# Reschedule the stream work around the second differential-attention phase: earlier key transposes, an earlier band-query load, and stream normalisation and the second output-weight split moved into the output-projection loop

A Trainium2 kernel in raw Bass, reviewed for correctness before it was run.

## The reference

~~~python
import math
import jax, jax.numpy as jnp
from jax import lax
import numpy as np
D_MODEL = 1024
BATCH = 1
SEQ = 1024
DEPTH = 1
DEC_BATCH = 8
DEC_SEQ = 16
PAST_LEN = 512
CHUNK = 64
HEAD_DIM = 64
A_HEADS = 8
A_KV_HEADS = 2
A_GROUP = A_HEADS // A_KV_HEADS
WINDOW = 128
WINDOW_CHUNKS = WINDOW // CHUNK
B_HEADS = 4
B_VDIM = 2 * HEAD_DIM
N_MEM = 256
X_HEADS = 4
X_HEAD_DIM = D_MODEL // X_HEADS
D_FF = 4 * D_MODEL
ROPE_THETA = 10000.0
EPS = 1e-6
Q_BLOCK = 128
A_Q = A_HEADS * HEAD_DIM
A_KV = A_KV_HEADS * HEAD_DIM
B_QK = B_HEADS * 2 * HEAD_DIM
B_V = B_HEADS * B_VDIM
D_IN = A_Q + 2 * A_KV + 2 * B_QK + B_V
D_MIX = A_Q + B_V
kernel_name = "hybrid_swa_sink_diffattn_stream_step"
def rmsnorm(x, g):
    xf = x.astype(jnp.float32)
    y = xf * lax.rsqrt(jnp.mean(xf * xf, axis=-1, keepdims=True) + EPS) * g.astype(jnp.float32)
    return y.astype(x.dtype)
def rope(x, pos):
    d = x.shape[-1]
    half = d // 2
    inv = ROPE_THETA ** (-jnp.arange(half, dtype=jnp.float32) * 2.0 / d)
    ang = pos.astype(jnp.float32)[:, None] * inv[None, :]
    shape = (ang.shape[0],) + (1,) * (x.ndim - 3) + (half,)
    cos = jnp.cos(ang).reshape(shape)
    sin = jnp.sin(ang).reshape(shape)
    xf = x.astype(jnp.float32)
    x1, x2 = xf[..., :half], xf[..., half:]
    return jnp.concatenate([x1 * cos - x2 * sin, x2 * cos + x1 * sin], axis=-1).astype(x.dtype)
def project(xn, w_in, pos):
    b, s = xn.shape[:2]
    p = xn @ w_in
    cuts = [A_Q, A_Q + A_KV, A_Q + 2 * A_KV, A_Q + 2 * A_KV + B_QK, A_Q + 2 * A_KV + 2 * B_QK]
    qa, ka, va, qb, kb, vb = jnp.split(p, cuts, axis=-1)
    qa = rope(qa.reshape(b, s, A_HEADS, HEAD_DIM), pos)
    ka = rope(ka.reshape(b, s, A_KV_HEADS, HEAD_DIM), pos)
    va = va.reshape(b, s, A_KV_HEADS, HEAD_DIM)
    qb = rope(qb.reshape(b, s, B_HEADS, 2, HEAD_DIM), pos)
    kb = rope(kb.reshape(b, s, B_HEADS, 2, HEAD_DIM), pos)
    vb = vb.reshape(b, s, B_HEADS, B_VDIM)
    return qa, ka, va, qb, kb, vb
def swa_core(q, k, v, mask, sink):
    s = jnp.einsum('bnqkgd,bnskd->bnkgqs', q, k).astype(jnp.float32) * (HEAD_DIM ** -0.5)
    s = jnp.where(mask[None, :, None, None], s, -jnp.inf)
    sk = sink.astype(jnp.float32)[None, None, :, :, None, None]
    m = jnp.maximum(jnp.max(s, axis=-1, keepdims=True), sk)
    p = jnp.exp(s - m)
    denom = jnp.sum(p, axis=-1, keepdims=True) + jnp.exp(sk - m)
    w = (p / denom).astype(v.dtype)
    return jnp.einsum('bnkgqs,bnskd->bnqkgd', w, v)
def swa_prompt(qa, ka, va, sink):
    b, s = qa.shape[:2]
    nc = s // CHUNK
    qc = qa.reshape(b, nc, CHUNK, A_KV_HEADS, A_GROUP, HEAD_DIM)
    padw = ((0, 0), (WINDOW_CHUNKS, 0), (0, 0), (0, 0), (0, 0))
    kp = jnp.pad(ka.reshape(b, nc, CHUNK, A_KV_HEADS, HEAD_DIM), padw)
    vp = jnp.pad(va.reshape(b, nc, CHUNK, A_KV_HEADS, HEAD_DIM), padw)
    kband = jnp.concatenate([kp[:, j:j + nc] for j in range(WINDOW_CHUNKS + 1)], axis=2)
    vband = jnp.concatenate([vp[:, j:j + nc] for j in range(WINDOW_CHUNKS + 1)], axis=2)
    jchunk = jnp.arange((WINDOW_CHUNKS + 1) * CHUNK) // CHUNK
    valid = (jnp.arange(nc)[:, None] - WINDOW_CHUNKS + jchunk[None, :]) >= 0
    mask = jnp.broadcast_to(valid[:, None, :], (nc, CHUNK, valid.shape[1]))
    o = swa_core(qc, kband, vband, mask, sink.reshape(A_KV_HEADS, A_GROUP))
    return o.reshape(b, s, A_Q)
def swa_sample(qa, ka, va, ck, cv, sink):
    b, q = qa.shape[:2]
    k_all = jnp.concatenate([ck, ka], axis=1)
    v_all = jnp.concatenate([cv, va], axis=1)
    mask = jnp.ones((1, q, k_all.shape[1]), dtype=bool)
    o = swa_core(qa.reshape(b, 1, q, A_KV_HEADS, A_GROUP, HEAD_DIM), k_all[:, None], v_all[:, None],
                 mask, sink.reshape(A_KV_HEADS, A_GROUP))
    return o.reshape(b, q, A_Q), k_all[:, -WINDOW:], v_all[:, -WINDOW:]
def diff_core(q, k, v, mask, lam):
    s = jnp.einsum('bqhcd,bkhcd->bhcqk', q, k).astype(jnp.float32) * (HEAD_DIM ** -0.5)
    s = jnp.where(mask, s, -jnp.inf)
    p = jax.nn.softmax(s, axis=-1)
    a = p[:, :, 0] - lam * p[:, :, 1]
    return jnp.einsum('bhqk,bkhe->bqhe', a.astype(v.dtype), v)
def diff_prompt(qb, kb, vb, lam):
    b, s = qb.shape[:2]
    nqb = s // Q_BLOCK
    qblk = jnp.moveaxis(qb.reshape(b, nqb, Q_BLOCK, B_HEADS, 2, HEAD_DIM), 1, 0)
    kchunk = jnp.arange(s) // CHUNK
    def blk(args):
        i, qi = args
        qchunk = (i * Q_BLOCK + jnp.arange(Q_BLOCK)) // CHUNK
        mask = kchunk[None, :] <= qchunk[:, None]
        return diff_core(qi, kb, vb, mask, lam)
    o = lax.map(blk, (jnp.arange(nqb), qblk))
    return jnp.moveaxis(o, 0, 1).reshape(b, s, B_HEADS, B_VDIM)
def diff_sample(qb, kb, vb, ck, cv, lam):
    k_all = jnp.concatenate([ck, kb], axis=1)
    v_all = jnp.concatenate([cv, vb], axis=1)
    mask = jnp.ones((qb.shape[1], k_all.shape[1]), dtype=bool)
    return diff_core(qb, k_all, v_all, mask, lam)
def mem_kv(mem, g_mem, w_xkv):
    b, n = mem.shape[:2]
    kv = (rmsnorm(mem, g_mem) @ w_xkv).reshape(b, n, 2, X_HEADS, X_HEAD_DIM)
    return kv[:, :, 0], kv[:, :, 1]
def cross_attn(hn, mk, mv, w_xq, w_xo):
    b, s = hn.shape[:2]
    q = (hn @ w_xq).reshape(b, s, X_HEADS, X_HEAD_DIM)
    sc = jnp.einsum('bqhd,bkhd->bhqk', q, mk).astype(jnp.float32) * (X_HEAD_DIM ** -0.5)
    p = jax.nn.softmax(sc, axis=-1).astype(mv.dtype)
    o = jnp.einsum('bhqk,bkhd->bqhd', p, mv).reshape(b, s, D_MODEL)
    return o @ w_xo
def sq_relu_mlp(hn, w_up, w_down):
    return jnp.square(jax.nn.relu(hn @ w_up)) @ w_down
def setup_inputs(seed: int = 0) -> dict:
    key = jax.random.key(seed)
    ks = jax.random.split(key, 32)
    f32 = jnp.float32
    nrm = lambda k, shape, scale: jax.random.normal(k, shape, f32) * scale
    gain = lambda k, shape: 1.0 + 0.02 * jax.random.normal(k, shape, f32)
    return {
        "x_prompt": nrm(ks[0], (BATCH, SEQ, D_MODEL), 1.0),
        "x_sample": nrm(ks[1], (DEC_BATCH, DEC_SEQ, D_MODEL), 1.0),
        "cache_swa_k": nrm(ks[2], (DEPTH, DEC_BATCH, WINDOW, A_KV_HEADS, HEAD_DIM), 1.0),
        "cache_swa_v": nrm(ks[3], (DEPTH, DEC_BATCH, WINDOW, A_KV_HEADS, HEAD_DIM), 1.0),
        "cache_diff_k": nrm(ks[4], (DEPTH, DEC_BATCH, PAST_LEN, B_HEADS, 2, HEAD_DIM), 1.0),
        "cache_diff_v": nrm(ks[5], (DEPTH, DEC_BATCH, PAST_LEN, B_HEADS, B_VDIM), 1.0),
        "cache_mem_k": nrm(ks[6], (DEPTH, DEC_BATCH, N_MEM, X_HEADS, X_HEAD_DIM), 1.0),
        "cache_mem_v": nrm(ks[7], (DEPTH, DEC_BATCH, N_MEM, X_HEADS, X_HEAD_DIM), 1.0),
        "mem_prompt": nrm(ks[8], (BATCH, N_MEM, D_MODEL), 1.0),
        "g_attn": gain(ks[9], (DEPTH, D_MODEL)),
        "w_in": nrm(ks[10], (DEPTH, D_MODEL, D_IN), D_MODEL ** -0.5),
        "a_sinks": nrm(ks[11], (DEPTH, A_HEADS), 1.0),
        "lam_q1": nrm(ks[12], (DEPTH, HEAD_DIM), 0.1),
        "lam_k1": nrm(ks[13], (DEPTH, HEAD_DIM), 0.1),
        "lam_q2": nrm(ks[14], (DEPTH, HEAD_DIM), 0.1),
        "lam_k2": nrm(ks[15], (DEPTH, HEAD_DIM), 0.1),
        "g_subln": gain(ks[16], (DEPTH, B_VDIM)),
        "w_out": nrm(ks[17], (DEPTH, D_MIX, D_MODEL), D_MIX ** -0.5),
        "g_mem": gain(ks[18], (DEPTH, D_MODEL)),
        "w_xkv": nrm(ks[19], (DEPTH, D_MODEL, 2 * D_MODEL), D_MODEL ** -0.5),
        "g_cross": gain(ks[20], (DEPTH, D_MODEL)),
        "w_xq": nrm(ks[21], (DEPTH, D_MODEL, D_MODEL), D_MODEL ** -0.5),
        "w_xo": nrm(ks[22], (DEPTH, D_MODEL, D_MODEL), D_MODEL ** -0.5),
        "g_mlp": gain(ks[23], (DEPTH, D_MODEL)),
        "w_up": nrm(ks[24], (DEPTH, D_MODEL, D_FF), D_MODEL ** -0.5),
        "w_down": nrm(ks[25], (DEPTH, D_FF, D_MODEL), D_FF ** -0.5),
        "g_final": gain(ks[26], (D_MODEL,)),
    }
def reference(x_prompt, x_sample, cache_swa_k, cache_swa_v, cache_diff_k, cache_diff_v, cache_mem_k, cache_mem_v,
              mem_prompt, g_attn, w_in, a_sinks, lam_q1, lam_k1, lam_q2, lam_k2, g_subln, w_out, g_mem, w_xkv,
              g_cross, w_xq, w_xo, g_mlp, w_up, w_down, g_final):
    f32 = jnp.float32
    pos_p = jnp.arange(x_prompt.shape[1])
    pos_s = PAST_LEN + jnp.arange(x_sample.shape[1])
    hp, hs = x_prompt, x_sample
    p_swa_k, p_swa_v, p_diff_k, p_diff_v, p_mem_k, p_mem_v = [], [], [], [], [], []
    s_swa_k, s_swa_v, s_diff_k, s_diff_v = [], [], [], []
    for l in range(DEPTH):
        lam_init = 0.8 - 0.6 * math.exp(-0.3 * l)
        lam = (jnp.exp(jnp.sum(lam_q1[l].astype(f32) * lam_k1[l].astype(f32)))
               - jnp.exp(jnp.sum(lam_q2[l].astype(f32) * lam_k2[l].astype(f32))) + lam_init)
        qa, ka, va, qb, kb, vb = project(rmsnorm(hp, g_attn[l]), w_in[l], pos_p)
        oa = swa_prompt(qa, ka, va, a_sinks[l])
        ob = rmsnorm(diff_prompt(qb, kb, vb, lam), g_subln[l]) * (1.0 - lam_init)
        ob = ob.reshape(hp.shape[0], hp.shape[1], B_V)
        hp = hp + jnp.concatenate([oa, ob], axis=-1) @ w_out[l]
        mk, mv = mem_kv(mem_prompt, g_mem[l], w_xkv[l])
        hp = hp + cross_attn(rmsnorm(hp, g_cross[l]), mk, mv, w_xq[l], w_xo[l])
        hp = hp + sq_relu_mlp(rmsnorm(hp, g_mlp[l]), w_up[l], w_down[l])
        p_swa_k.append(ka[:, -WINDOW:]); p_swa_v.append(va[:, -WINDOW:])
        p_diff_k.append(kb); p_diff_v.append(vb)
        p_mem_k.append(mk); p_mem_v.append(mv)
        qa, ka, va, qb, kb, vb = project(rmsnorm(hs, g_attn[l]), w_in[l], pos_s)
        oa, nk, nv = swa_sample(qa, ka, va, cache_swa_k[l], cache_swa_v[l], a_sinks[l])
        ob = rmsnorm(diff_sample(qb, kb, vb, cache_diff_k[l], cache_diff_v[l], lam), g_subln[l]) * (1.0 - lam_init)
        ob = ob.reshape(hs.shape[0], hs.shape[1], B_V)
        hs = hs + jnp.concatenate([oa, ob], axis=-1) @ w_out[l]
        hs = hs + cross_attn(rmsnorm(hs, g_cross[l]), cache_mem_k[l], cache_mem_v[l], w_xq[l], w_xo[l])
        hs = hs + sq_relu_mlp(rmsnorm(hs, g_mlp[l]), w_up[l], w_down[l])
        s_swa_k.append(nk); s_swa_v.append(nv)
        s_diff_k.append(kb); s_diff_v.append(vb)
    y_prompt = rmsnorm(hp, g_final)
    y_sample = rmsnorm(hs, g_final)
    return (y_prompt, y_sample,
            jnp.stack(p_swa_k), jnp.stack(p_swa_v), jnp.stack(p_diff_k), jnp.stack(p_diff_v),
            jnp.stack(p_mem_k), jnp.stack(p_mem_v),
            jnp.stack(s_swa_k), jnp.stack(s_swa_v), jnp.stack(s_diff_k), jnp.stack(s_diff_v))
_drawn_inputs = setup_inputs
def setup_inputs(seed=0):
    import zlib
    import numpy as np
    out = dict(_drawn_inputs(seed))
    spreads = {}
    factors = {'g_attn': 2.848,
     'a_sinks': 8.0,
     'lam_q2': 8.0,
     'g_subln': 5.172,
     'g_mem': 2.902,
     'g_cross': 8.0,
     'g_mlp': 3.461,
     'g_final': 2.788}
    for name, (base, spread) in spreads.items():
        noise = np.random.default_rng([zlib.crc32(name.encode()), seed]).standard_normal(out[name].shape)
        drawn = base * np.exp(spread * noise) if base else spread * noise
        out[name] = __import__('jax').numpy.asarray(drawn.astype(out[name].dtype))
    for name, factor in factors.items():
        out[name] = (out[name] * factor).astype(out[name].dtype)
    return out
~~~

## The kernel before

This version passed the check below.

Parts that the change does not touch are left out, as marked.

~~~python
from contextlib import ExitStack
import concourse.bass as bass
from concourse import mybir
F32 = mybir.dt.float32
F32R = mybir.dt.float32r
ALU = mybir.AluOpType
ACT = mybir.ActivationFunctionType
AX = mybir.AxisListType
P = 128
D = 1024
KD = D // P
SEQ, DECB, DECS = 1024, 8, 16
PT = SEQ // P
TT = PT + 1
TOK = TT * P
HD = 64
EPS = 1e-6
NMEM = 256
MT = NMEM // P
UC = 256
UE = KD * UC
DFF = 4 * D
GF = 2
NG = DFF // (GF * P)
CH = 3 * P
NC3 = TOK // CH
NEG = -1e30
LAM_INIT = 0.2
PAST = 512
SWAS = [("swas", b, 0) for b in range(DECB)]
SWA = [("swa", t, j) for t in range(PT) for j in range(2)]
DIFF = [("diff", hd, t) for hd in range(4) for t in range(PT)]
DIFFS = [("diffs", b, 0) for b in range(DECB)]
CROSS = [("cross", t, pair) for t in range(PT) for pair in range(2)]
CROSSS = [("crosss", pr, 0) for pr in range(DECB // 2)]
MIXED = [s for n, c in enumerate(CROSS) for s in ([c, CROSSS[n // 4]] if n % 4 == 1 else [c])]
HEADS_1 = DIFF[:2 * PT]
BANDED = SWA[:4] + SWAS + SWA[4:]
# ... lines 39 to 41 left out
STEPS = HEADS_1 + BANDED + HEADS_2 + MIXED
I_BAND = len(HEADS_1)
I_D2 = I_BAND + len(BANDED)
I_X = I_D2 + len(HEADS_2)
I_END = len(STEPS)
STEP_NO = {s: i for i, s in enumerate(STEPS)}
DIFF_NO = {STEP_NO[s]: n for n, s in enumerate(DIFF)}
I_LAST = STEP_NO[DIFFS[-1]]
I_SWAS_END = STEP_NO[SWAS[-1]] + 1
HALVES = {"swa": 2, "swas": 1, "diff": 2, "diffs": 1, "cross": 1, "crosss": 1}
# ... lines 52 to 63 left out
H_AT = running(HALVES[s[0]] for s in STEPS)
G_AT = running(turn_groups(s) for s in STEPS)
PREP = {i: [] for i in range(-2, I_END)}
Q_TILES = [0, 1, PT, *range(2, PT)]
for _k in range(3):
    PREP[I_BAND - 5 + _k].append((("k_swa", _k), 7))
for _k in range(2):
    PREP[I_BAND - 2 + _k].append((("kc_swa", _k), 7))
PREP[I_BAND - 1].append((("q_swa", 0), 7))
PREP[I_BAND].append((("q_swa", 1), 7))
PREP[I_BAND + 2].append((("q_swa", PT), 7))
for _t in range(2, PT):
    PREP[STEP_NO[("swa", _t, 0)] - 2].append((("q_swa", _t), 7))
for _h in range(2, 4):
    for _g in range(4):
        PREP[STEP_NO[("diff", _h, 0)] - 3 + min(_g, 2)].append((("head", 4 * _h + _g), 7))
PREP[I_D2] += [(("q8", 0), 7), (("k8", 0), 7)]
for _g in range(4):
    PREP[I_D2 + 2].append((("mem", _g), 7))
for _b in range(DECB):
    for _g in range(4):
        PREP[STEP_NO[DIFFS[_b]] - 2 + _g // 2].append((("kc_diff", 4 * _b + _g), 7))
PREP[I_LAST + 4].append((("mix8", 0), 7))
for _m in range(DECB + 1):
    for _g in range(4):
        _i = -2 if _m < 3 else STEP_NO[CROSSS[(_m - 3) // 2]] + (4 * ((_m - 3) % 2) + _g) // 2
        PREP[_i].append((("k_x", 4 * _m + _g), 2 + _g % 2))
_ORDER = [*range(I_X), -2, *range(I_X, I_END)]
for _i in range(I_D2, I_X):
    _kind, _x, _t = STEPS[_i]
    _free = 3 if _kind == "diffs" else 1 - _i % 2 if _t < 4 else 7
    PREP[_i] = [(what, _free if n % 2 and what[0] in ("kc_diff", "mem") else bank) for n, (what, bank) in enumerate(PREP[_i])]
PREP_LIST = [(i, what, bank) for i in _ORDER for what, bank in PREP[i]]
PREP_NO = {what: n for n, (_, what, _) in enumerate(PREP_LIST)}
UNIT_ORDER = [7, 5, 3, 2, 0, 1, 8, 6, 4]
Q_BESIDE, Q_KV, Q_OUT = 3 * TT, 9 * TT, 9 * TT + 8 * MT
def _dealt():
# ... lines 101 to 115 left out
KV_BESIDE = [I_D2 + _i for _i in (5, 8, 10, 12, 13, 14, 16, 17, 18, 19, 20, 21, 22, 23, 24, 25)]
BESIDE = _dealt()
BESIDE_AT = {q: i for i, qs in BESIDE.items() for q in qs}
I_IN_DONE = BESIDE_AT[Q_KV - 1]
I_KV_DONE = BESIDE_AT[Q_OUT - 1]
# ... lines 121 to 135 left out
def build(nc, a, o):
    ctx = ExitStack()
    with ctx:
        def dram(name, shape):
            return nc.dram_tensor(name, shape, F32).ap()
        def whole(t):
            return t[(slice(None),) * len(t.shape)]
        def sb(name, shape, dt=F32):
            return ctx.enter_context(nc.sbuf_tensor(name, shape, dt))
        def region(*sets):
            out = []
            for n, tensors in enumerate(sets):
                guards = [nc.sbuf_tensor(*t) for t in tensors]
# ... lines 149 to 155 left out
        def sem(name):
            return ctx.enter_context(nc.semaphore(name))
# ... lines 158 to 163 left out
        def passing(stack, name, shape, dt=F32):
            return whole(stack.enter_context(nc.sbuf_tensor(name, shape, dt)))
# ... lines 166 to 277 left out
        banks = ctx.enter_context(nc.psum_tensor("banks", [P, 8 * 512], F32))
# ... lines 279 to 372 left out
        U_IN, U_KV, U_OUT, U_XQ, U_XO, U_MLP = 0, 9, 17, 21, 25, 29
# ... lines 374 to 376 left out
        Q_IN, Q_XQ = 0, Q_OUT + 4 * TT
        Q_XO = Q_XQ + 24
        Q_END = Q_XO + 4 * TT
# ... lines 380 to 386 left out
        def wview(buf, u):
            return buf[:, wslot(u), :].rearrange("p (k n) -> p k n", k=KD)
        def first_step(u):
            if u < U_KV:
                return Q_IN + (u - U_IN) * TT
            if u < U_OUT:
                return Q_KV + (u - U_KV) * MT
            if u < U_XQ:
                return Q_OUT + (u - U_OUT) * TT
            if u < U_XO:
                return Q_XQ + (u - U_XQ) * 6
            return Q_XO + (u - U_XO) * TT
        def last_step(u):
            return first_step(u + 1) - 1
        UNIT_AT = {first_step(u): u for u in range(U_OUT)}
        SPLIT_0 = 4
        HI_AT, LO_AT = {i: [] for i in range(I_X + 4)}, {i: [] for i in range(I_X + 4)}
        for u in range(SPLIT_0 - 1, U_OUT + 1):
            begun = BESIDE_AT[first_step(u)] if u < U_OUT else I_KV_DONE
            if u < U_KV:
                for half in range(2):
                    HI_AT[begun + half].append((u + 1, (2 * half, 2 * half + 1)))
                    LO_AT[begun + 1 + half].append((u + 1, (2 * half, 2 * half + 1)))
            else:
                HI_AT[begun].append((u + 1, None))
                LO_AT[begun + 1].append((u + 1, None))
        def bank_of(q):
            if Q_BESIDE <= q < Q_OUT:
                return ps[beside_bank(q)][:, 0:UC]
            return ps[q % 4][:, 0:UC]
        def roped_turn(q):
            u, t = divmod(q - Q_IN, TT)
            return 8 * (u - 1) + t if u in (1, 2) and t < PT else None
        def roped_out(n):
# ... lines 421 to 478 left out
        OSTORED = [i for i in range(I_X) if STEPS[i][0] in ("swa", "diff")]
# ... lines 480 to 499 left out
        def scores_before(i, j):
            first = I_X if i >= I_X else 0
            return max((H_AT[m] + k + 1 for m in range(first, i) for k in range(HALVES[STEPS[m][0]])
                        if score_banks(m, k) & score_banks(i, j)), default=None)
        def prepared(n):
            low = [what[0] in ("head", "mem") for _, what, _ in PREP_LIST[:n + 1]]
            return (s_preplo, sum(low)) if low[-1] else (s_prepev, n + 1 - sum(low))
# ... lines 507 to 541 left out
        PHASES = ((None, 0, I_X), (-2, I_X, I_END))
        block = ctx.enter_context(nc.Block())
        @block.sync
        def _(sp):
# ... lines 546 to 559 left out
            def load_constants():
# ... lines 561 to 564 left out
                sp.dma_start(sink[:, :], a["a_sinks"][0].partition_broadcast(P)).then_inc(s_const, 16)
                sp.dma_start(sink_row[:, :], a["a_sinks"][0].unsqueeze(1).to_broadcast([8, DECS])).then_inc(s_const, 16)
                sp.dma_start(subln[:, :], a["g_subln"][0].partition_broadcast(P)).then_inc(s_const, 16)
            sp.dma_start(ident[:, :], a["c_ident"]).then_inc(s_ident, 16)
            load_tile(0, x_tile(0))
# ... lines 570 to 579 left out
            load_constants()
            def load_band_queries(n):
                if n >= 2:
                    sp.wait_ge(s_prep, PREP_NO[("q_swa", Q_TILES[n - 2])] + 1)
                t = Q_TILES[n]
                sp.dma_start(q_raw[:, n % 2, :], q_swa_d[t * P:(t + 1) * P, :]).then_inc(s_q_in[n % 2], 16)
# ... lines 586 to 589 left out
            def load_stream_keys(b, half):
                if b >= 1:
                    sp.wait_ge(s_prep, PREP_NO[("kc_diff", 4 * b - 4 + 2 * half + 1)] + 1)
                rows = slice(2 * half * P, 2 * half * P + 2 * P)
                sp.dma_start(kc_diff[:, 2 * half:2 * half + 2, :],
                             a["cache_diff_k"][0, b, rows].rearrange("(t p) h c d -> p t (h c d)", p=P))\
                    .then_inc(s_kd[half], 16)
            def load_stream_values(b):
                if b == 0:
                    sp.wait_ge(s_mxs, MT)
                else:
                    sp.wait_ge(s_av, STEP_NO[DIFFS[b - 1]] + 1)
                sp.dma_start(vc_diff, a["cache_diff_v"][0, b].rearrange("(t p) h d -> p t (h d)", p=P))\
                    .then_inc(s_vd, 16)
                sp.dma_start(vn_diff[0:DECS], dv_s[b * DECS:(b + 1) * DECS, :]).then_inc(s_vd, 16)
            def load_head_queries_keys(hd):
                if hd == 2:
                    sp.wait_ge(s_av, I_SWAS_END)
                else:
                    sp.wait_ge(s_prep, PREP_NO[("head", 4 * hd - 1)] + 1)
                cs = slice(hd * P, (hd + 1) * P)
                for dst, src in ((head_q, q_diff_d[0:SEQ, cs]), (head_k, dk_p[:, cs])):
                    sp.dma_start(dst, src.rearrange("(t p) n -> p t n", p=P)).then_inc(s_head_in[hd % 2], 16)
            def load_head_values(hd, signal):
                sp.dma_start(head_v[hd], dv_p[:, hd * P:(hd + 1) * P].rearrange("(t p) n -> p t n", p=P))\
                    .then_inc(signal[hd % 2], 16)
            sp.wait_ge(s_tr, 2 * F_MIX)
            wait_stored(0)
            load_head_values(0, s_v01)
            load_head_values(1, s_v01)
            sp.wait_ge(s_av, PT)
            wait_stored(3)
            sp.dma_start(k_raw_swa, kv_swa_d[:, 0:P].rearrange("(t p) n -> p t n", p=P)).then_inc(s_kv_in, 16)
            sp.dma_start(kc_swa, a["cache_swa_k"].rearrange("l b s h d -> s (l b) (h d)")).then_inc(s_kv_in, 16)
            wait_stored(5)
            load_band_queries(0)
            load_band_queries(1)
            sp.wait_ge(s_sc, H_AT[I_BAND])
            sp.dma_start(v_swa, kv_swa_d[:, P:2 * P].rearrange("(t p) n -> p t n", p=P)).then_inc(s_v_in, 16)
            sp.dma_start(vn_swa[0:DECS], kv_swa_d[SEQ:TOK, P:2 * P].rearrange("(b q) n -> q b n", q=DECS))\
                .then_inc(s_swa_in, 16)
            load_band_queries(2)
            sp.wait_ge(s_av, I_BAND)
            sp.dma_start(vc_swa, a["cache_swa_v"].rearrange("l b s h d -> s (l b) (h d)")).then_inc(s_swa_in, 16)
            for n in range(3, 8):
                load_band_queries(n)
            sp.wait_ge(s_gemm, Q_KV)
            for i in range(4):
                sp.wait_ge(s_store[i], stored_in[i])
            load_head_queries_keys(2)
            load_band_queries(8)
            sp.dma_start(q8, q_diff_d[SEQ:TOK, :]).then_inc(s_q8, 16)
            sp.dma_start(k8, dk_s).then_inc(s_q8, 16)
            load_head_values(2, s_head_in)
            load_stream_keys(0, 0)
            load_stream_keys(0, 1)
            sp.dma_start(gain_mem, a["g_mem"][0].partition_broadcast(P)).then_inc(s_gmem, 16)
            for m in range(MT):
                sp.dma_start(memx[:, m, :], a["mem_prompt"][0, m * P:(m + 1) * P, :]).then_inc(s_xm, 16)
            load_head_values(3, s_head_in)
            load_head_queries_keys(3)
            for b in range(DECB):
                if b + 1 < DECB:
                    load_stream_keys(b + 1, 0)
                    load_stream_keys(b + 1, 1)
                load_stream_values(b)
            def load_mix(t):
# ... lines 657 to 660 left out
                if t >= 2:
                    sp.wait_ge(s_tr, 2 * (f - 1))
                sp.dma_start(scaled[:, f % 2, :], mix_d[t * P:(t + 1) * P, :]).then_inc(s_mix[f % 2], 16)
            sp.wait_ge(s_prep, PREP_NO[("head", 15)] + 1)
            load_mix(0)
            load_mix(1)
            sp.wait_ge(s_gemm, Q_OUT)
            for t in range(3):
                sp.dma_start(h[:, t, :], x_tile(t)).then_inc(s_h, 16)
            load_mix(2)
            load_mix(3)
# ... lines 672 to 675 left out
            load_mix(5)
            sp.wait_ge(s_mix8d, 16 * 9)
            for t in range(6, TT):
                sp.dma_start(h[:, t, :], x_tile(t)).then_inc(s_h_late, 16)
# ... lines 680 to 686 left out
            def load_memory_keys(m):
                if m >= 3:
                    sp.wait_ge(s_prep, PREP_NO[("k_x", 4 * (m - 2) + 3)] + 1)
                src = mem_k if m == 0 else a["cache_mem_k"][0, m - 1].rearrange("s h d -> s (h d)")
                for kb in range(MT):
                    sp.dma_start(k_raw(m, kb), src[kb * P:(kb + 1) * P, :]).then_inc(sem_of(s_kx, m)[0], 16)
            def load_memory_values(m):
                if m == 3:
                    sp.wait_ge(s_prep, PREP_NO[("k_x", 3)] + 1)
                if m >= 4:
                    sp.wait_ge(s_av, STEP_NO[CROSSS[(m - 4) // 2]] + 1)
                src = mem_v if m == 0 else a["cache_mem_v"][0, m - 1].rearrange("s h d -> s (h d)")
                for kb in range(MT):
                    sp.dma_start(v_mem(m, kb), src[kb * P:(kb + 1) * P, :]).then_inc(sem_of(s_vx, m)[0], 16)
            def load_queries(t):
# ... lines 702 to 704 left out
                if n > 2:
                    sp.wait_ge(s_sc, H_AT[STEP_NO[("cross", t - 2, 1)] + 1])
                sp.dma_start(qx[n % 2], qx_d[:, t * P:(t + 1) * P].rearrange("(k p) t -> p k t", p=P))\
                    .then_inc(s_qx[n % 2], 16)
# ... lines 709 to 741 left out
            sp.wait_ge(s_av, I_END)
            sp.wait_ge(*prepared(len(PREP_LIST) - 1))
            for t in range(TT):
                sp.dma_start(h[:, t, :], h1_d[t * P:(t + 1) * P, :]).then_inc(s_hback[t], 16)
# ... lines 746 to 775 left out
        def _(pool):
            pool.memset(mhalf[:, :], -0.5).then_inc(s_mhalf, 1)
            pool.wait_ge(s_mhalf, 1)
            def rsqrt(f):
                n = norm_no(f)
                pool.wait_ge(s_sq, n + 1)
                pool.tensor_scalar(rstd[:, n:n + 1], sumsq[:, n:n + 1], 1.0 / D, EPS, ALU.mult, ALU.add).then_inc(s_var, 1)
                pool.wait_ge(s_var, n + 1)
                pool.tensor_tensor(rstd[:, n:n + 1], rstd[:, n:n + 1], mhalf[:, 0:1], ALU.pow).then_inc(s_rstd, 1)
            def store(q):
                pool.wait_ge(s_evac, q + 1)
# ... lines 787 to 798 left out
            for dst, src in ((sk_s, "cache_swa_k"), (sv_s, "cache_swa_v")):
                old = a[src].rearrange("l b s h d -> (l b) s (h d)")
                pool.dma_start(dst[:, 0:P - DECS, :], old[:, DECS:P, :]).then_inc(s_cache, 16)
            def rsqrt_mem():
                cs = slice(mem_no(0), mem_no(MT))
                pool.wait_ge(s_msq, MT)
                pool.tensor_scalar(rstd[:, cs], sumsq[:, cs], 1.0 / D, EPS, ALU.mult, ALU.add).then_inc(s_mvar, 1)
                pool.wait_ge(s_mvar, 1)
                pool.tensor_tensor(rstd[:, cs], rstd[:, cs], mhalf[:, 0:MT], ALU.pow).then_inc(s_mrstd, 1)
            def head_scale(i):
                n = DIFF_NO[i]
                k = i % 4
                pool.wait_ge(s_osq, n + 1)
                pool.tensor_scalar(ovar[:, k, 0:1], osum[:, k, 0:1], 1.0 / P, EPS, ALU.mult, ALU.add).then_inc(s_ovar, 1)
                pool.wait_ge(s_ovar, n + 1)
                pool.tensor_tensor(orstd[:, k, 0:1], ovar[:, k, 0:1], mhalf[:, 0:1], ALU.pow).then_inc(s_orstd, 1)
                pool.wait_ge(s_orstd, n + 1)
                pool.tensor_tensor(oscale[:, k:k + 1], orstd[:, k, 0:1], rden[:, k, 0:1], ALU.mult).then_inc(s_oscale, 1)
            def store_heads(i):
                kind, x, y = STEPS[i]
                k = slot_of(i)
                if kind == "swa":
                    pool.wait_ge(s_out, i + 1)
                    dst = mix_d[x * P:(x + 1) * P, 0:512].rearrange("p (v j d) -> p v j d", v=2, j=2)[:, :, y, :]
                    pool.dma_start(dst, ostage[:, k, :].rearrange("p (v d) -> p v d", v=2)).then_inc(s_ostore[k], 16)
                    return
                pool.wait_ge(s_ofin, DIFF_NO[i] + 1)
                dst = mix_d[y * P:(y + 1) * P, 512 + x * P:512 + (x + 1) * P]
                pool.dma_start(dst, ostage[:, k, 0:dst.shape[1]]).then_inc(s_ostore[k], 16)
            for i in range(I_X + 3):
                if i == I_BAND + 1:
                    pool.wait_ge(s_sc, H_AT[I_BAND])
                    pool.memset(zs, 0.0).then_inc(s_zero, 1)
                if i == I_D2 - 2:
                    pool.wait_ge(s_gemm, Q_KV)
                    pool.memset(zd, 0.0).then_inc(s_zero, 1)
                if i == I_D2 + 1:
                    rsqrt_mem()
                if i == I_LAST + 5:
                    pool.wait_ge(s_mix8q, DECB)
                    pool.tensor_scalar(ovar8[:, :], osum8[:, :], 1.0 / P, EPS, ALU.mult, ALU.add).then_inc(s_mix8v, 1)
                    pool.wait_ge(s_mix8v, 1)
                    pool.tensor_tensor(orstd8[:, :], ovar8[:, :], mhalf[:, :], ALU.pow).then_inc(s_mix8r, 1)
                if i == I_LAST + 7:
                    pool.wait_ge(*prepared(PREP_NO[("mix8", 0)]))
                    pool.dma_start(mix_d[SEQ:TOK, 0:512], mix8[:, 0:512]).then_inc(s_mix8d, 16)
                    pool.wait_ge(s_mix8, 1)
                    for hd in range(4):
                        dst = mix_d[SEQ:TOK, 512 + hd * P:512 + (hd + 1) * P].rearrange("(h b q) d -> h q b d", h=2, q=DECS)
                        for n in range(2):
                            pool.dma_start(dst[n], o8_rows[n][32 * hd:32 * hd + DECS]).then_inc(s_mix8d, 16)
                if i >= 3 and i - 3 in ostore_no:
                    store_heads(i - 3)
                if 2 <= i < I_X + 2 and STEPS[i - 2][0] == "diff":
                    head_scale(i - 2)
                for q in BESIDE.get(i, ()):
                    store(q)
            for t in range(TT):
                rsqrt(F_N2 + t)
            for q in range(Q_XQ, Q_XO):
                store(q)
            for t in range(TT):
                rsqrt(F_N3 + t)
            for t in range(TT):
                rsqrt(F_FIN + t)
            pool.wait_ge(s_cache, 32)
            for i in range(4):
                pool.wait_ge(s_store[i], store_count[i])
        @block.scalar
        def _(act):
            def copy(out, in_, **kw):
                return nc.scalar.activation(out, in_, ACT.Copy, **kw)
            def split_hi(u):
                act.wait_ge(s_raw[u % 2], 16 * (u // 2 + 1))
                if u >= 2:
                    act.wait_ge(s_gemm, last_step(u - 2) + 1)
                copy(w_hi[:, wslot(u), :], w_raw[:, u % 2, :]).then_inc(s_whi, 1)
            def square(f):
# ... lines 877 to 883 left out
                nc.scalar.activation(scaled[:, f % 2, :], feed_source(f), ACT.Square,
                                     accum_out=sumsq[:, n:n + 1]).then_inc(s_sq, 1)
            def turned_hi(f, tok):
                for j in range(2):
# ... lines 888 to 933 left out
            def mem_squares():
                for m in range(MT):
                    act.wait_ge(s_xm, 16 * MT)
                    n = mem_no(m)
                    nc.scalar.activation(memsc[:, m, :], memx[:, m, :], ACT.Square,
                                         accum_out=sumsq[:, n:n + 1]).then_inc(s_msq, 1)
            def prep_out(n):
                what, k = PREP_LIST[n][1]
# ... lines 942 to 1028 left out
            def out_act(i):
                kind, x, y = STEPS[i]
                if kind == "diff":
                    act.wait_ge(s_av, i + 1)
                    nc.scalar.activation(junk[:, :], out_bank(i)[:, 0:P], ACT.Square, scale=rden[:, i % 4, 0:1],
                                         accum_out=osum[:, i % 4, 0:1]).then_inc(s_osq, 1)
                if kind == "cross":
                    act.wait_ge(s_av, i + 1)
                    copy(xt_hi[:, 4 * y:4 * y + 4, x * P:(x + 1) * P],
                         out_bank(i).rearrange("p (k t) -> p k t", k=4)).then_inc(s_ohi, 1)
                if kind == "crosss":
                    act.wait_ge(s_oct, x + 1)
                    copy(sample_columns(xt_hi, x), turned_back(i)).then_inc(s_ohi, 1)
            def attention(before, first, end):
                for what, _ in PREP.get(before, ()):
                    prep_out(PREP_NO[what])
                for i in range(first, end + 3):
                    if first == 0 and i == I_LAST + 5:
                        act.wait_ge(s_out, I_LAST + 1)
                        act.wait_ge(*prepared(PREP_NO[("mix8", 0)]))
                        for b in range(DECB):
                            if b >= 4:
                                act.wait_ge(s_mix8q, b - 3)
                            nc.scalar.activation(mix_t[:, b % 4, :], o8[b], ACT.Square,
                                                 accum_out=osum8[:, b:b + 1]).then_inc(s_mix8q, 1)
                    def outputs():
                        if first <= i - 2 < end and STEPS[i - 2][0] != "crosss":
                            out_act(i - 2)
                    if first <= i - 3 < end and STEPS[i - 3][0] == "crosss":
                        out_act(i - 3)
                    if first <= i - 2 < end:
                        turned_out(i - 2)
                    if i < end:
                        for what, _ in PREP[i][:1]:
                            prep_out(PREP_NO[what])
                        exps(i, outputs)
                        for what, _ in PREP[i][1:]:
                            prep_out(PREP_NO[what])
                    else:
                        outputs()
                    if i == I_D2:
                        mem_squares()
                    for q in BESIDE.get(i, ()) if first == 0 else ():
                        if q in UNIT_AT:
                            unit_begun(UNIT_AT[q])
                    if first == 0 and i == I_KV_DONE:
                        unit_begun(U_OUT)
                    if first == 0:
                        for u, parts in HI_AT[i]:
                            split_hi_parts(u, parts)
            attention(*PHASES[0])
            for t in range(TT):
                if t == 0:
                    act.wait_ge(s_av, I_X)
                turned_hi(F_MIX + t, t * P)
            unit_begun(U_OUT + 1)
            split_hi(U_OUT + 2)
            split_hi(U_OUT + 3)
            split_hi(U_XQ)
            def norm_beside(feed, end):
                for t in range(TT):
                    act.wait_ge(s_evac, end - TT + t + 1)
                    square(feed + t)
                    if t >= 2:
                        turned_hi(feed + t - 2, (t - 2) * P)
                for t in (TT - 2, TT - 1):
                    turned_hi(feed + t, t * P)
            norm_beside(F_N2, Q_XQ)
            for u in range(U_XQ + 1, U_XO + 1):
                split_hi(u)
            act.wait_ge(s_gemm, Q_XO)
# ... lines 1100 to 1110 left out
            def hidden_hi(ci, parity, free):
# ... lines 1112 to 1117 left out
                for b in range(GF):
                    act.wait_ge(s_relu, ci * 2 + (b + 1))
                    nc.scalar.activation(hid_hi[:, parity, b, :], sq[:, parity, b, :], ACT.Square).then_inc(s_hhi, 1)
            def final_square(t):
                act.wait_ge(s_hadd, NG * 18 - 18 + 2 * (t + 1))
# ... lines 1123 to 1146 left out
        def _(dve):
            V = nc.vector
            rows_done = [0]
            def row(op):
                op.then_inc(s_row, 1)
                rows_done[0] += 1
                dve.wait_ge(s_row, rows_done[0])
            def split_lo(u):
                dve.wait_ge(s_whi, u + 1)
                V.tensor_tensor(w_lo[:, wslot(u), :], w_raw[:, u % 2, :], w_hi[:, wslot(u), :].bitcast(F32),
                                ALU.subtract).then_inc(s_wlo, 1)
            def scale(f, gains):
# ... lines 1159 to 1161 left out
                V.scalar_tensor_tensor(scaled[:, f % 2, :], feed_source(f), rstd[:, n:n + 1], gain[:, :],
                                       ALU.mult, ALU.mult).then_inc(s_xs, 1)
            def turned_lo(f, tok):
                for j in range(2):
                    n = 2 * f + j
# ... lines 1167 to 1171 left out
            def split_lo_parts(u, parts):
# ... lines 1173 to 1175 left out
                for c in parts:
                    if c == 3:
                        dve.wait_ge(s_whi, u + 1)
                    else:
                        dve.wait_ge(s_whp, 3 * (u - SPLIT_0) + c + 1)
                    cs = slice(512 * c, 512 * c + 512)
                    last = V.tensor_tensor(w_lo[:, wslot(u), cs], w_raw[:, u % 2, cs], w_hi[:, wslot(u), cs].bitcast(F32),
# ... lines 1183 to 1186 left out
            def finish_projection(q):
# ... lines 1188 to 1204 left out
                dve.wait_ge(s_evac, q)
                V.tensor_tensor(ra.rearrange("p (h s j) -> p h s j", h=hh, s=2), x, cos, ALU.mult).then_inc(s_rope, 1)
                V.tensor_tensor(rb.rearrange("p (h s j) -> p h s j", h=hh, s=2), x[:, :, ::-1, :], sin,
                                ALU.mult).then_inc(s_rope, 1)
# ... lines 1209 to 1268 left out
            def scale_mem():
                dve.wait_ge(s_mrstd, 1)
                dve.wait_ge(s_gmem, 16)
                for m in range(MT):
                    n = mem_no(m)
                    V.scalar_tensor_tensor(memsc[:, m, :], memx[:, m, :], rstd[:, n:n + 1], gain_mem,
                                           ALU.mult, ALU.mult).then_inc(s_mxs, 1)
            masks = [0]
            def row_max(i, parts):
# ... lines 1278 to 1300 left out
            def combine(i):
# ... lines 1302 to 1311 left out
                if kind == "swas":
                    p = prob_parts(i, 0)
                    V.tensor_scalar(p, p, rden[:, k, 0:1], None, ALU.mult).then_inc(s_comb, 1)
                elif kind == "diff":
                    row(V.scalar_tensor_tensor(ratio[:, k, :], den[:, k, 0:1], rden[:, k, 1:2], neg_lam[:, :],
                                               ALU.mult, ALU.mult))
                    p0, p1 = prob_parts(i, 0)[:, 0, :], prob_parts(i, 1)[:, 0, :]
                    V.scalar_tensor_tensor(p0, p1, ratio[:, k, :], p0, ALU.mult, ALU.add).then_inc(s_comb, 1)
                elif kind == "diffs":
                    dve.wait_ge(s_pt, G_AT[i - 1])
                    V.tensor_scalar(pick_c[:, i % 2, :], pick[:, :], rden[:, k, 0:1], lam_row[:, 0:1],
                                    ALU.mult, ALU.mult).then_inc(s_comb, 1)
                else:
                    p = prob_parts(i, 0)
                    V.tensor_tensor(p, p, rden[:, k, 0:n].unsqueeze(2).to_broadcast([P, n, NMEM]),
                                    ALU.mult).then_inc(s_comb, 1)
            def out_dve(i):
                kind, x, y = STEPS[i]
# ... lines 1330 to 1350 left out
                else:
# ... lines 1352 to 1356 left out
                    else:
                        last = V.tensor_tensor(sample_columns(xt_lo, x), turned_back(i),
                                               sample_columns(xt_hi, x).bitcast(F32), ALU.subtract)
                last.then_inc(s_out, 1)
            def finish_head(i):
                dve.wait_ge(s_out, i + 1)
                dve.wait_ge(s_oscale, DIFF_NO[i] + 1)
                o = ostage[:, slot_of(i), 0:P]
# ... lines 1365 to 1372 left out
            def own_stream(i):
# ... lines 1374 to 1376 left out
                row(V.tensor_scalar(o, bank[:, 0:256], side[:, 0:1], None, ALU.mult))
                V.scalar_tensor_tensor(o, bank[:, 256:512], side[:, 1:2], o, ALU.mult, ALU.add).then_inc(s_oc, 1)
            def head_low(n):
                k = PREP_LIST[n][1][1]
                hd, g = divmod(k, 4)
                src = ps[PREP_LIST[n][2]]
                cs = slice(512 * (g % 2), 512 * (g % 2) + 512)
                dve.wait_ge(s_headhi, k - 8 + 1)
                if g < 2:
                    V.scalar_tensor_tensor(q_lo[hd][:, cs], src, HD ** -0.5, q_hi[hd][:, cs].bitcast(F32),
                                           ALU.mult, ALU.subtract).then_inc(s_preplo, 1)
                else:
                    V.tensor_tensor(k_lo[hd][:, cs], src, k_hi[hd][:, cs].bitcast(F32),
                                    ALU.subtract).then_inc(s_preplo, 1)
            def attention(before, first, end):
                for i in range(first, end + 3):
                    if first == 0 and i == I_LAST + 6:
                        dve.wait_ge(s_mix8r, 1)
                        for b in range(DECB):
                            last = V.scalar_tensor_tensor(o8[b], o8[b], orstd8[:, b:b + 1], subln[:, :],
                                                          ALU.mult, ALU.mult)
                        last.then_inc(s_mix8, 1)
                    if i == first == I_X:
                        row(V.memset(zx[:, :, :, :], 0.0))
                        dve.wait_ge(s_qx[0], 16)
                        src = qx[0].rearrange("p k (b r q) -> p k b r q", r=2, q=DECS)
                        for r in range(2):
                            V.tensor_copy(zx[:, :, r::2, 16 * r:16 * r + 16], src[:, :, :, r, :]).then_inc(s_zx, 1)
                    ahead = int(i < end and STEPS[i][0] == "diff")
                    if first <= i - 3 < end:
                        out_dve(i - 3)
                    if ahead:
                        row_max(i, [0])
                    if first <= i - 3 < end and STEPS[i - 3][0] == "diff":
                        finish_head(i - 3)
                    if first <= i - 1 < end:
                        combine(i - 1)
                    if i < end:
                        row_max(i, range(ahead, HALVES[STEPS[i][0]]))
                        for what, _ in PREP[i]:
                            if what[0] == "head":
                                head_low(PREP_NO[what])
                            if what[0] == "mem":
                                mem_low(PREP_NO[what])
                    if i == I_D2 + 1:
                        scale_mem()
                    if first == 0:
                        for u, parts in LO_AT[i]:
                            split_lo_parts(u, parts)
                        for q in BESIDE.get(i, ()):
                            finish_beside(q)
                    if first <= i - 2 < end and STEPS[i - 2][0] == "crosss":
                        own_stream(i - 2)
            attention(*PHASES[0])
            dve.wait_ge(s_h, 16 * 3)
            for t in range(TT):
                if t == 4:
                    dve.wait_ge(s_h_mid, 16 * 3)
                if t == 7:
                    dve.wait_ge(s_h_late, 16 * 3)
                turned_lo(F_MIX + t, t * P)
                if t >= 1:
                    add_residual(Q_OUT + t - 1, Q_OUT)
            def norm_beside(feed, gains, t):
                if t >= 1:
                    scale(feed + t - 1, gains)
                if t >= 2:
                    turned_lo(feed + t - 2, (t - 2) * P)
            for q in range(Q_OUT + TT - 1, Q_XQ):
                add_residual(q, Q_OUT)
                c, t = divmod(q - Q_OUT, TT)
                if t == 0 and 1 <= c:
                    split_lo(U_OUT + c + 1)
                if c == 3:
                    norm_beside(F_N2, 2, t)
            scale(F_N2 + TT - 1, 2)
# ... lines 1453 to 1488 left out
            def final_scale(t):
# ... lines 1490 to 1492 left out
                V.scalar_tensor_tensor(h[:, t, :], h[:, t, :], rstd[:, n:n + 1], gain[:, :],
                                       ALU.mult, ALU.mult).then_inc(s_y, 1)
            def add_down(ci, odd, c, after=None):
                for d in range(6):
                    t, half = 3 * c + d // 2, d % 2
                    dst = h[:, t, 512 * half:512 * half + 512]
                    dve.wait_ge(s_down, ci * 6 + (d + 1))
                    V.tensor_tensor(dst, dst, ps[4 + (6 * (3 * odd + c) + d) % 4], ALU.add).then_inc(s_hadd, 1)
                    if after is not None and d in after:
                        after[d]()
# ... lines 1503 to 1532 left out
        def _(pe):
            mm = nc.tensor.matmul
            tr = nc.tensor.transpose
            def turn(f):
                if f == F_MIX + 1:
                    pe.wait_ge(s_evac, Q_OUT)
                    pe.wait_ge(s_out, I_X)
                if F_MIX <= f < F_N2:
                    pe.wait_ge(s_mix[f % 2], 16 * ((f - F_MIX) // 2 + 1))
                else:
                    pe.wait_ge(s_xs, norm_no(f) + 1)
# ... lines 1544 to 1973 left out
_INS = ['x_prompt', 'x_sample', 'cache_swa_k', 'cache_swa_v', 'cache_diff_k', 'cache_diff_v', 'cache_mem_k',
        'cache_mem_v', 'mem_prompt', 'g_attn', 'w_in', 'a_sinks', 'lam_q1', 'lam_k1', 'lam_q2', 'lam_k2', 'g_subln',
        'w_out', 'g_mem', 'w_xkv', 'g_cross', 'w_xq', 'w_xo', 'g_mlp', 'w_up', 'w_down', 'g_final']
_OUTS = [('y_prompt', (1, SEQ, D)), ('y_sample', (DECB, DECS, D)),
# ... lines 1978 to 1982 left out
def _constants():
# ... lines 1984 to 1986 left out
    pos = np.concatenate([np.arange(SEQ), np.tile(PAST + np.arange(DECS), DECB)]).astype(np.float32)
# ... lines 1988 to 1996 left out
def kernel(**inputs):
# ... lines 1998 to 2004 left out
    for name, x in given.items():
        arrays[f"in_{name}"] = x
        a[name] = nc.dram_tensor(f"in_{name}", x.shape, mybir.dt.from_np(x.dtype), kind="ExternalInput").ap()
    for name, shape in _OUTS:
        o[name] = nc.dram_tensor(f"out_{name}", shape, F32, kind="ExternalOutput").ap()
# ... lines 2010 to 2013 left out
~~~

## The change

The change takes work off the critical steps at the end of the first attention phase. The cached stream keys are transposed one step earlier for every stream but the first, and the last band-query tile is fetched along with its siblings instead of behind the wait for the input projection. The squares, rsqrt, scaling and stores of the stream heads, and the hi/lo split of weight unit `U_OUT + 1`, move out of the attention loops. They now sit between the first mix tiles of the output projection, where ScalarE, VectorE and Pool have room.

~~~diff
--- before.py
+++ after.py
@@ -81,9 +81,9 @@
 for _g in range(4):
     PREP[I_D2 + 2].append((("mem", _g), 7))
 for _b in range(DECB):
     for _g in range(4):
-        PREP[STEP_NO[DIFFS[_b]] - 2 + _g // 2].append((("kc_diff", 4 * _b + _g), 7))
+        PREP[STEP_NO[DIFFS[_b]] - (3 if _b >= 1 else 2) + _g // 2].append((("kc_diff", 4 * _b + _g), 7))
 PREP[I_LAST + 4].append((("mix8", 0), 7))
 for _m in range(DECB + 1):
     for _g in range(4):
         _i = -2 if _m < 3 else STEP_NO[CROSSS[(_m - 3) // 2]] + (4 * ((_m - 3) % 2) + _g) // 2
@@ -400,10 +400,10 @@
             return first_step(u + 1) - 1
         UNIT_AT = {first_step(u): u for u in range(U_OUT)}
         SPLIT_0 = 4
         HI_AT, LO_AT = {i: [] for i in range(I_X + 4)}, {i: [] for i in range(I_X + 4)}
-        for u in range(SPLIT_0 - 1, U_OUT + 1):
-            begun = BESIDE_AT[first_step(u)] if u < U_OUT else I_KV_DONE
+        for u in range(SPLIT_0 - 1, U_OUT):
+            begun = BESIDE_AT[first_step(u)]
             if u < U_KV:
                 for half in range(2):
                     HI_AT[begun + half].append((u + 1, (2 * half, 2 * half + 1)))
                     LO_AT[begun + 1 + half].append((u + 1, (2 * half, 2 * half + 1)))
@@ -630,15 +630,14 @@
                 .then_inc(s_swa_in, 16)
             load_band_queries(2)
             sp.wait_ge(s_av, I_BAND)
             sp.dma_start(vc_swa, a["cache_swa_v"].rearrange("l b s h d -> s (l b) (h d)")).then_inc(s_swa_in, 16)
-            for n in range(3, 8):
+            for n in range(3, TT):
                 load_band_queries(n)
             sp.wait_ge(s_gemm, Q_KV)
             for i in range(4):
                 sp.wait_ge(s_store[i], stored_in[i])
             load_head_queries_keys(2)
-            load_band_queries(8)
             sp.dma_start(q8, q_diff_d[SEQ:TOK, :]).then_inc(s_q8, 16)
             sp.dma_start(k8, dk_s).then_inc(s_q8, 16)
             load_head_values(2, s_head_in)
             load_stream_keys(0, 0)
@@ -833,27 +832,25 @@
                     pool.wait_ge(s_gemm, Q_KV)
                     pool.memset(zd, 0.0).then_inc(s_zero, 1)
                 if i == I_D2 + 1:
                     rsqrt_mem()
-                if i == I_LAST + 5:
-                    pool.wait_ge(s_mix8q, DECB)
-                    pool.tensor_scalar(ovar8[:, :], osum8[:, :], 1.0 / P, EPS, ALU.mult, ALU.add).then_inc(s_mix8v, 1)
-                    pool.wait_ge(s_mix8v, 1)
-                    pool.tensor_tensor(orstd8[:, :], ovar8[:, :], mhalf[:, :], ALU.pow).then_inc(s_mix8r, 1)
-                if i == I_LAST + 7:
-                    pool.wait_ge(*prepared(PREP_NO[("mix8", 0)]))
-                    pool.dma_start(mix_d[SEQ:TOK, 0:512], mix8[:, 0:512]).then_inc(s_mix8d, 16)
-                    pool.wait_ge(s_mix8, 1)
-                    for hd in range(4):
-                        dst = mix_d[SEQ:TOK, 512 + hd * P:512 + (hd + 1) * P].rearrange("(h b q) d -> h q b d", h=2, q=DECS)
-                        for n in range(2):
-                            pool.dma_start(dst[n], o8_rows[n][32 * hd:32 * hd + DECS]).then_inc(s_mix8d, 16)
                 if i >= 3 and i - 3 in ostore_no:
                     store_heads(i - 3)
                 if 2 <= i < I_X + 2 and STEPS[i - 2][0] == "diff":
                     head_scale(i - 2)
                 for q in BESIDE.get(i, ()):
                     store(q)
+            pool.wait_ge(s_mix8q, DECB)
+            pool.tensor_scalar(ovar8[:, :], osum8[:, :], 1.0 / P, EPS, ALU.mult, ALU.add).then_inc(s_mix8v, 1)
+            pool.wait_ge(s_mix8v, 1)
+            pool.tensor_tensor(orstd8[:, :], ovar8[:, :], mhalf[:, :], ALU.pow).then_inc(s_mix8r, 1)
+            pool.wait_ge(*prepared(PREP_NO[("mix8", 0)]))
+            pool.dma_start(mix_d[SEQ:TOK, 0:512], mix8[:, 0:512]).then_inc(s_mix8d, 16)
+            pool.wait_ge(s_mix8, 1)
+            for hd in range(4):
+                dst = mix_d[SEQ:TOK, 512 + hd * P:512 + (hd + 1) * P].rearrange("(h b q) d -> h q b d", h=2, q=DECS)
+                for n in range(2):
+                    pool.dma_start(dst[n], o8_rows[n][32 * hd:32 * hd + DECS]).then_inc(s_mix8d, 16)
             for t in range(TT):
                 rsqrt(F_N2 + t)
             for q in range(Q_XQ, Q_XO):
                 store(q)
@@ -1042,16 +1039,8 @@
             def attention(before, first, end):
                 for what, _ in PREP.get(before, ()):
                     prep_out(PREP_NO[what])
                 for i in range(first, end + 3):
-                    if first == 0 and i == I_LAST + 5:
-                        act.wait_ge(s_out, I_LAST + 1)
-                        act.wait_ge(*prepared(PREP_NO[("mix8", 0)]))
-                        for b in range(DECB):
-                            if b >= 4:
-                                act.wait_ge(s_mix8q, b - 3)
-                            nc.scalar.activation(mix_t[:, b % 4, :], o8[b], ACT.Square,
-                                                 accum_out=osum8[:, b:b + 1]).then_inc(s_mix8q, 1)
                     def outputs():
                         if first <= i - 2 < end and STEPS[i - 2][0] != "crosss":
                             out_act(i - 2)
                     if first <= i - 3 < end and STEPS[i - 3][0] == "crosss":
@@ -1075,13 +1064,25 @@
                         unit_begun(U_OUT)
                     if first == 0:
                         for u, parts in HI_AT[i]:
                             split_hi_parts(u, parts)
+            def stream_squares():
+                act.wait_ge(s_out, I_LAST + 1)
+                act.wait_ge(*prepared(PREP_NO[("mix8", 0)]))
+                for b in range(DECB):
+                    if b >= 4:
+                        act.wait_ge(s_mix8q, b - 3)
+                    nc.scalar.activation(mix_t[:, b % 4, :], o8[b], ACT.Square,
+                                         accum_out=osum8[:, b:b + 1]).then_inc(s_mix8q, 1)
             attention(*PHASES[0])
             for t in range(TT):
                 if t == 0:
                     act.wait_ge(s_av, I_X)
                 turned_hi(F_MIX + t, t * P)
+                if t == 1:
+                    split_hi(U_OUT + 1)
+                if t == 2:
+                    stream_squares()
             unit_begun(U_OUT + 1)
             split_hi(U_OUT + 2)
             split_hi(U_OUT + 3)
             split_hi(U_XQ)
@@ -1389,14 +1390,8 @@
                     V.tensor_tensor(k_lo[hd][:, cs], src, k_hi[hd][:, cs].bitcast(F32),
                                     ALU.subtract).then_inc(s_preplo, 1)
             def attention(before, first, end):
                 for i in range(first, end + 3):
-                    if first == 0 and i == I_LAST + 6:
-                        dve.wait_ge(s_mix8r, 1)
-                        for b in range(DECB):
-                            last = V.scalar_tensor_tensor(o8[b], o8[b], orstd8[:, b:b + 1], subln[:, :],
-                                                          ALU.mult, ALU.mult)
-                        last.then_inc(s_mix8, 1)
                     if i == first == I_X:
                         row(V.memset(zx[:, :, :, :], 0.0))
                         dve.wait_ge(s_qx[0], 16)
                         src = qx[0].rearrange("p k (b r q) -> p k b r q", r=2, q=DECS)
@@ -1427,15 +1422,24 @@
                             finish_beside(q)
                     if first <= i - 2 < end and STEPS[i - 2][0] == "crosss":
                         own_stream(i - 2)
             attention(*PHASES[0])
-            dve.wait_ge(s_h, 16 * 3)
+            def stream_scale():
+                dve.wait_ge(s_mix8r, 1)
+                for b in range(DECB):
+                    last = V.scalar_tensor_tensor(o8[b], o8[b], orstd8[:, b:b + 1], subln[:, :], ALU.mult, ALU.mult)
+                last.then_inc(s_mix8, 1)
             for t in range(TT):
+                turned_lo(F_MIX + t, t * P)
+                if t == 1:
+                    split_lo(U_OUT + 1)
+                    dve.wait_ge(s_h, 16 * 3)
+                if t == 3:
+                    stream_scale()
                 if t == 4:
                     dve.wait_ge(s_h_mid, 16 * 3)
                 if t == 7:
                     dve.wait_ge(s_h_late, 16 * 3)
-                turned_lo(F_MIX + t, t * P)
                 if t >= 1:
                     add_residual(Q_OUT + t - 1, Q_OUT)
             def norm_beside(feed, gains, t):
                 if t >= 1:
~~~

## The check

The check is the build for the chip, then a run in the instruction-level simulator with its race detector on. The run must end, and the outputs must be finite and agree with the reference within bounds. The ways it can end:

A. it passes
B. a data race: two accesses to the same memory (SBUF, PSUM or DRAM) that nothing orders, a PSUM bank conflict among them
C. a semaphore race: a wait that different increments can meet, or an increment or clear that is not ordered with a wait and can change what the wait sees
D. deadlock or hang: instructions wait on each other for ever, whether the build finds the cycle, the simulator stops, or the run times out
E. NaN or inf turns up in an output or on the way
F. wrong values: finite, but they differ from the reference by more than the check allows
G. a read of memory that was never written or still holds another tile's data, or an access out of bounds
H. the build refuses the kernel: no space, an operand or instruction that the hardware rules do not allow, or a check of the builder such as low-precision accumulation
I. the chip stops the program with an error

## The review, before the run

**Key transposes one step earlier (least trusted).** `PREP[STEP_NO[DIFFS[_b]] - (3 if _b >= 1 else 2) + _g // 2]` moves groups 0..3 of stream b≥1 to steps -3, -3, -2, -2. `HEADS_2` is not shown. Assume the tightest likely layout, one diff step between streams, and let x be the step of stream b-1.
- SP order: `load_stream_values(b)` waits for `s_av` of x, and only then are the keys of b+2 issued. Those keys are now transposed at x+3, where it was x+4. ScalarE's `out_act(i - 2)` waits for `s_av` inside iteration i, so PE issues that product at x+2. The chain closes, but with one step to spare.
- Raw buffer: each half is reloaded only after `PREP_NO[("kc_diff", 4 * b - 4 + 2 * half + 1)] + 1`. No two loads on one `s_kd` are in flight together.
- Transposed buffer: groups 0 and 1 of b are now evacuated before the scores of b-1. This needs two slots, and the allocation is not shown. With two slots the previous reader is stream b-2, whose scores ScalarE has already consumed in `exps`. With one slot this would be a deadlock or an overwrite.
- Banks: the loop that rewrites `PREP[_i]` runs after the appends, so banks follow the new steps. In steady state each diff or diffs step still carries two kc groups, so the pattern of banks 7, 3 and `1 - _i % 2` is kept. One step before stream 0 now carries four groups. `I_D2 + 2` already carried four `mem` groups, so repeated use of a bank within a step is exercised.
- `PREP_NO` and `prepared` are recomputed from the new lists.

**Band query 8.** `Q_TILES[8]` is 7. Its slot 0 was last used by n=6, tile 5, and `PREP_NO[("q_swa", Q_TILES[n - 2])] + 1` covers that. The DRAM rows are covered by `wait_stored(5)`, as for n=3..7. The new wait resolves at about `I_BAND + 16`. The head-2 loads behind it are first needed at `I_D2 - 3 = I_BAND + 21`. No cycle.

**Weight unit 18 (`U_OUT + 1`).** The old entry used `None`, apparently the whole-unit split. `split_hi` adds one to `s_whi` and `split_lo` one to `s_wlo`, in unit order, before units 19 to 21. `split_hi(18)` waits for `s_gemm >= Q_OUT`, so the weight slot of unit 16 is free. Both splits sit after tile 1 and before `unit_begun(U_OUT + 1)`.

ScalarE no longer waits for `Q_OUT` before `turned_hi(F_MIX)`. It still has `s_av >= I_X` and the transposes' own semaphore. The Trainium skill's TensorE page says matmuls complete in program order, so transposes issued after the KV gemms also order those gemms' reads. A hidden overlay of `xt` with memory operands would be the risk.

**Residual loads.** `s_h >= 48` is now waited for at t=1, ahead of the first `add_residual(Q_OUT)`. The `s_h_mid` wait at t=4 precedes residual tile 3, and the `s_h_late` wait at t=7 precedes tile 6.

**Stream normalisation.** ScalarE squares after tile 2, Pool raises `s_mix8r`, VectorE scales at t=3, and Pool issues 1 + 4·2 = 9 DMAs. SP's `wait_ge(s_mix8d, 16 * 9)` is met exactly. Mix tiles 0..5 are loaded before that wait, so t=3 is reachable without it. Pool has finished its attention loop.

`mix_t` reuse keeps the `b - 3` wait, and `o8` is read, scaled and stored in a semaphore chain. The late h tiles wait for those stores. The guard on the middle h tiles is hidden. If they overlay `mix_t` and relied on the old earlier squares, that would be a race.

**Numerics.** Formulas, operands and shapes are unchanged.

Chances: A 65%, B 13%, C 3%, D 11%, E 1%, F 3%, G 2%, H 1%, I 1%.

Forecast: A.

## The result

The version passed the check. It also gave the right result on a Trainium2 chip.

## Which parts matter

Each of these was run through the same check:

- the change without its part at lines 837 to 856 (from `if i == I_LAST + 5:`) of the kernel before: deadlocked ("DeadlockException: Deadlock detected! / simulate(): machine quiescent with 9 timeline(s) still parked — deadlock: /   core 0 I-10732: parked on SemWait { wait: SyncWait { sync_type: semaphore, id: 109, ant_name: Some("s_wlo"), wait_mode: sem_ge_imm, wait_value: Some(18), wait_reg: None }, receive_overhead_ns: 12 }")
- the change without its part at lines 1431 to 1437 (from `dve.wait_ge(s_h, 16 * 3)`) of the kernel before: deadlocked ("DeadlockException: Deadlock detected! / simulate(): machine quiescent with 14 timeline(s) still parked — deadlock: /   core 0 I-10907: parked on SemWait { wait: SyncWait { sync_type: semaphore, id: 115, ant_name: Some("s_mix1"), wait_mode: sem_ge_imm, wait_value: Some(64), wait_reg: None }, receive_overhead_ns: 12 }")

## Why

The riskiest part is the chain that normalises the stream heads, because it crosses four engines. ScalarE raises `s_mix8q` in `stream_squares`, Pool answers with `s_mix8r`, VectorE scales and raises `s_mix8`, and Pool stores. SP then passes `sp.wait_ge(s_mix8d, 16 * 9)`. Pool issues 1 + 4·2 = 9 DMAs of 16, so the count is met exactly.

**Pool's wait had to move with ScalarE's squares.** With Pool's part left in its old place, the kernel deadlocked. In code order:
- Pool's `pool.wait_ge(s_mix8q, DECB)` then stands in trip `I_LAST + 5`, in front of `head_scale(i - 2)`, which is step `I_LAST + 3`.
- ScalarE raises `s_mix8q` only after `attention(*PHASES[0])` and the mix tiles up to t=2.
- Before the turn of the second mix tile, PE has `pe.wait_ge(s_out, I_X)`. VectorE raises the last of those in trip `I_X + 2`.
- VectorE's trip `I_LAST + 6` comes earlier. The old branch at `I_LAST + 7` ran inside `range(I_X + 3)`, so `I_LAST + 6` is at most `I_X + 1`. In that trip `finish_head` waits for `s_oscale` of step `I_LAST + 3`, which Pool has not issued.

So Pool waits for ScalarE, ScalarE for PE, PE for VectorE, and VectorE for Pool. The printed wait, `s_wlo` at 18, fits this. Unit 17, `U_OUT`, is the eighteenth unit, and its low split belongs to a late VectorE trip. The message does not name the engine that waits. In the passing version Pool's loop is over before it waits, so VectorE can finish the phase.

**VectorE's part had to arrive too.** Without it nothing raises `s_mix8`, because the old branch in the attention loop is gone. Pool parks at `pool.wait_ge(s_mix8, 1)`, eight of the nine stores are never issued, and SP parks at the `16 * 9` wait. SP has loaded mix tiles only up to 5 by then, three per slot, or 48. The printed wait is `s_mix1` at 64, the fourth load on one slot, which matches PE's `16 * ((f - F_MIX) // 2 + 1)` for tile 6 or 7.

This also bounds where `stream_scale()` may stand. At t=3 it needs only tiles that SP loads before its wait. Behind the `s_h_late` wait at t=7 it would wait for loads that SP issues after `s_mix8d`. That placement was not run.

**Unit 18.** `range(SPLIT_0 - 1, U_OUT)` drops its split from the attention loops, and `split_hi(U_OUT + 1)` and `split_lo(U_OUT + 1)` replace it once each. They run before units 19 to 21, so `s_whi` and `s_wlo` still count one per unit. `split_hi` waits for `last_step(16) + 1`, which is `Q_OUT`, so the weight slot's last user is done. The run without VectorE's part also lacks this low split; the printed wait points at the mix loads and does not separate the two losses.

**Residual.** `dve.wait_ge(s_h, 16 * 3)` at t=1 still precedes the first `add_residual`, which also begins at t=1.

**Band query.** Load n=8 waits for tile 5 (`Q_TILES[6]`), the last user of its slot.

The earlier key transposes, the band-query load and the place of the unit-18 split were not run alone. They passed with the whole, under the race detector. The lines that allocate the key slots and guard the middle `h` tiles are left out, so the exact edges there are not settled, and nor is any gain in time.

## On a chip

A simulator pass leaves open how the nine Pool DMAs on `s_mix8d` land on real engines. The Trainium skill's page on DMA says that only the full count means all the data has landed, and the code waits for that full total, `16 * 9`. The version did give the right result on a Trainium2 chip.

## The review in hindsight

The forecast was right. The step that decided it was placing the normalisation chain against SP's order: "Mix tiles 0..5 are loaded before that wait, so t=3 is reachable without it. Pool has finished its attention loop". The two deadlocks show that both halves carry weight. Leave Pool in its loop, or leave out VectorE's part and with it the raise of `s_mix8`, and the kernel deadlocks.

There is one real flaw in the paragraph on key transposes. "`out_act(i - 2)` waits for `s_av` inside iteration i, so PE issues that product at x+2" does not hold for step x. That step is a `diffs` step, and `out_act` has branches only for `diff`, `cross` and `crosss`, so it waits for nothing there. The bound has to come from a neighbouring `diff` step or from PE's own order. The conclusion survived, but "one step to spare" was not established. The review also did not say that Pool's move was required by ScalarE's, although the lines of `head_scale` and `finish_head` show it.

## What to carry to other kernels

When one link of a semaphore chain across engines moves later in program order, move every wait on it that stands in front of work the later place still depends on. Here a Pool wait left inside Pool's loop blocked VectorE's attention loop, whose last trip has to come before ScalarE's later raise. When work is deleted from one place and added in another, check that each increment still happens exactly once and ahead of the loads that wait for it, because leaving out the added half starves its waiters.
